# A change to a kernel

A Trainium2 kernel in raw Bass. Each change is traced through the code before it is run; then its result is given, and at the end why.

## The inputs

From the reference program:

~~~python
D_MODEL = 1024
BATCH = 1
SEQ = 256
DEPTH = 2
CHUNK = 64
LEFT_CHUNKS = 8
BAND = (LEFT_CHUNKS + 1) * CHUNK
HEAD_DIM = 64
N_HEADS_A = 8
N_HEADS_C = 8
WIDTH_A = N_HEADS_A * HEAD_DIM
WIDTH_C = N_HEADS_C * HEAD_DIM
POOL_WINDOWS = (2, 4, 8, 16)
N_POOL_GROUPS = 4
POOL_GROUP_DIM = 128
WIDTH_B = N_POOL_GROUPS * POOL_GROUP_DIM
REL_CLIP = 128
N_REL = 2 * REL_CLIP + 1
N_BRANCHES = 3
D_FF = 2816
Q_BLOCK = 128
N_MOD = 9
EPS = 1e-6
NEG_INF = -1e30
SPLIT_SIZES = (WIDTH_A, WIDTH_A, WIDTH_A, WIDTH_B, WIDTH_C, WIDTH_C, WIDTH_C, N_HEADS_C, N_BRANCHES * D_MODEL)
D_IN = sum(SPLIT_SIZES)
SPLIT_POINTS = tuple(int(p) for p in np.cumsum(SPLIT_SIZES)[:-1])
HEADS_PER_GROUP = 8
DILATION_GROUPS = ((128, 1), (512, 4), (2048, 16))
N_GROUPS = len(DILATION_GROUPS)
N_ATTN_HEADS = N_GROUPS * HEADS_PER_GROUP
QKV_WIDTH = N_ATTN_HEADS * HEAD_DIM
ATTN_OUT = HEADS_PER_GROUP * HEAD_DIM
CONV_WIDTH = D_MODEL
CONV_K = 3
NUM_BUCKETS = 32
MAX_DISTANCE = 2048
BLOCK = 128
def setup_inputs(seed=0):
    out = dict(first_inputs(seed))
    for name, value in second_inputs(seed + 1).items():
        if name != "x":
            out[name + "_2"] = value
    return out
def setup_inputs(seed=0):
    import zlib
    import numpy as np
    out = dict(_drawn_inputs(seed))
    spreads = {}
    factors = {'qk_gain': 7.405, 'pool_scale': 3.37}
    for name, (base, spread) in spreads.items():
        noise = np.random.default_rng([zlib.crc32(name.encode()), seed]).standard_normal(out[name].shape)
        drawn = base * np.exp(spread * noise) if base else spread * noise
        out[name] = __import__('jax').numpy.asarray(drawn.astype(out[name].dtype))
    for name, factor in factors.items():
        out[name] = (out[name] * factor).astype(out[name].dtype)
    return out
~~~

## The kernel

This version passes the check below. Parts that the changes do not touch are left out, as marked.

~~~python
from contextlib import ExitStack
import numpy as np
import concourse.bass as bass
from concourse import mybir
F32 = mybir.dt.float32
F32R = mybir.dt.float32r
ALU = mybir.AluOpType
ACT = mybir.ActivationFunctionType
AX_X = mybir.AxisListType.X
P = 128
D = 1024
S = 256
TT = S // P
DEPTH = 2
D_FF = 2816
HEAD = 64
GROUPS2 = 3
REL = 257
TAB = 384
EPS = 1e-6
NEG = -1e30
POOL_W = (2, 4, 8, 16)
SLOTS = 4
RAW = 4
STAGES = [("f", ("a", "b")[layer // 2], "f")[sub] for layer in range(4) for sub in range(3)]
UNITS = {"f": 33, "a": 36, "b": 48}
BLOCKS = (512, 256, 512, 512, 512, 512)
LAST = len(BLOCKS) - 1
PARTS = tuple(c // 256 for c in BLOCKS)
def ffn_units():
    gate, up, down, n = [], [], [], 0
    for i, parts in enumerate(PARTS):
        gate.append(n)
        up.append(n + parts)
        n += 2 * parts
        if i:
            down.append(n)
            n += PARTS[i - 1]
    down.append(n)
    return gate, up, down
GATE, UP, DOWN = ffn_units()
FIRST_COL = tuple(sum(BLOCKS[:i]) for i in range(len(BLOCKS)))
A_Q, A_K, A_V, B_U, C_Q, C_K, C_V, F_LIN, G_LIN = 0, 512, 1024, 1536, 2048, 2560, 3072, 3584, 3592
COLS_A = [("u", B_U), ("gb", G_LIN + D), ("gb", G_LIN + D + 512), ("q", A_Q), ("k", A_K), ("wb", None),
          ("q", C_Q), ("k", C_K), ("v", A_V), ("v", C_V),
          ("g", G_LIN), ("g", G_LIN + 512), ("g", G_LIN + 2 * D), ("g", G_LIN + 2 * D + 512)]
G_A, WA, WC, WO_A = 20, 28, 30, 32
WB = 10
TAKEN_A = [(0, 0), (1, 0), (0, 1), (1, 1), (2, 0), (2, 1), (8, 0), (8, 1), (9, 0), (9, 1),
           (10, 0), (10, 1), (11, 0), (11, 1), (12, 0), (12, 1), (13, 0), (13, 1)]
SUM_HEAD = 3
BANK_A = {0: 0, 1: 2, 2: 0, 3: 2, 4: 0, 6: 2, 7: 0, 8: 2, 9: 0, 10: 0, 11: 0, 12: 0, 13: 0}
PART_A = [0, 1, 2, 3, 4, 6, 7, 8, 9, 10, 11, 12, 13]
QK_A = (3, 4, 6, 7)
QKV2 = 1536
CONV2 = 3 * QKV2
BLOCKS_B = [("gc", CONV2 + 3 * D), ("gc", CONV2 + 3 * D + 512)] + [("v", 2 * QKV2 + 512 * i) for i in range(3)]
CHUNKS_B = ([(n, CONV2 + o + 256 * i) for i in range(4) for n, o in (("cc", D), ("ch", 2 * D))]
            + [("cb", CONV2 + 256 * i) for i in range(4)]
            + [("q", 256 * i) for i in range(6)] + [("k", QKV2 + 256 * i) for i in range(6)])
WCONV, G_B, WATTN, WO_B = 22, 38, 42, 44
TAKEN_B = [(0, 0), (1, 0), (0, 1), (1, 1), (2, 0), (2, 1), (3, 0), (3, 1), (4, 0), (4, 1),
           (5, 0), (5, 1), (6, 0), (6, 1)]
BANK_B = {0: 0, 1: 2, 2: 0, 3: 2, 4: 0, 5: 0, 6: 0}
def chunk_unit(j):
    return 10 + j if j < 12 else 14 + j
HEADS = {"a": 16, "b": 8}
TURNS = {"a": 1, "b": 3}
TURN_STEP, VALUE_STEP = {"a": 2, "b": 1}, {"a": 3, "b": 2}
HALVES_AT = {"f": ((4, 7), (10, 12), (15, 17), (20, 22), (24, 26), (28, 30)),
             "a": ((4, 5), (7, 9), (11, 13), (15, 17), (20, 22), (24, 26)),
             "b": ((4, 5), (8, 10), (14, 16), (26, 28), (30, 32), (34, 36))}
# ... lines 73 to 79 stand in the diff
class Signal:
    def __init__(self, sem, per, start=0):
        self.sem, self.start = sem, start
        self.base = [start + sum(per[k] for k in STAGES[:s]) for s in range(len(STAGES) + 1)]
    def at(self, s, k):
        return self.base[s] + k
def build(nc, t, out):
    ctx = ExitStack()
    with ctx:
        def sb(name, shape, dt=F32):
            return ctx.enter_context(nc.sbuf_tensor(name, shape, dt))
        def ps(name, shape):
            return ctx.enter_context(nc.psum_tensor(name, shape, F32))
        def signal(name, f=0, a=0, b=0, start=0):
            return Signal(ctx.enter_context(nc.semaphore(name)), {"f": f, "a": a, "b": b}, start)
        proj_at = -(-nc.sbuf_base // 32) * 32
        proj = sb("proj", [P, 32, S])
        w_extra = nc.alloc_sbuf_tensor_at("w_extra", [P, 2, 2, 2048], F32R, offset=proj_at)
        x = sb("x", [P, TT, D])
        h = sb("h", [P, 8, 2, S], F32R)
        work = sb("work", [P, TT, D])
        raw = sb("raw", [P, RAW, 2048])
        w_both_at = -(-nc.sbuf_base // 32) * 32
        w_both = sb("w_both", [P, SLOTS, 2, 2048], F32R)
        first_w = nc.alloc_sbuf_tensor_at("first_w", [P, 4, 8, 512], F32, offset=w_both_at)
        ada_sum = sb("ada_sum", [P, 512])
        y_at = -(-nc.sbuf_base // 32) * 32
        y = sb("y", [P, 8, 2, S], F32R)
        probs_odd = nc.alloc_sbuf_tensor_at("probs_odd", [P, 1152], F32, offset=y_at + 4 * 2 * S * 4)
        logits_odd = nc.alloc_sbuf_tensor_at("logits_odd", [P, 768], F32, offset=y_at + (4 * 2 * S + 1152) * 4)
        scale_all = sb("scale_all", [P, D])
        shift_all = sb("shift_all", [P, D])
        gate_all = sb("gate_all", [P, D])
        tok = sb("tok", [P, TT, 1536])
        temp = sb("temp", [P, 1152])
        probs_t = sb("probs_t", [P, 1152])
        bias_at = -(-nc.sbuf_base // 32) * 32
        bias_t = sb("bias_t", [P, 2, 768])
        ada_in_bias = nc.alloc_sbuf_tensor_at("ada_in_bias", [P, 2, 512], F32R, offset=bias_at)
        ada_in_y = nc.alloc_sbuf_tensor_at("ada_in_y", [P, 2, 512], F32R, offset=y_at + 4 * 2 * S * 4)
        const = sb("const", [P, CONSTS])
        params = sb("params", [P, PARAMS])
        seed = sb("seed", [P, 512])
        c_act = sb("c_act", [P, 2, 8])
        squares = sb("squares", [P, TT, 2])
        norms = sb("norms", [P, 3, TT])
        var, root, rstd = norms[:, 0, :], norms[:, 1, :], norms[:, 2, :]
        ones_r = sb("ones_r", [P, 1], F32R)
        head_sq = sb("head_sq", [P, TT, 8])
        head_root = sb("head_root", [P, TT, 8])
        head_rstd = sb("head_rstd", [P, TT, 8])
        eps = sb("eps", [P, 2])
        cum_both = nc.alloc_sbuf_tensor_at("cum_both", [P, S], F32R, offset=bias_at + 4 * S)
        f_raw = bias_t[:, 1, 2 * S:2 * S + 64].rearrange("p (k n) -> p k n", k=8)
        f_val = bias_t[0:8, 1, S:2 * S]
        f_abs = bias_t[0:8, 1, 2 * S:3 * S]
        logf = bias_t[:, 0, 2 * S:3 * S].rearrange("p (t n) -> p t n", t=TT)
        cum_q = bias_t[:, 1, S:S + 16].rearrange("p (t h) -> p t h", t=TT)
        f_both = sb("f_both", [P, 8, 2, 8], F32R)
        f_bias = sb("f_bias", [8, DEPTH])
# ... lines 140 to 227 left out
        ada_used = signal("ada_used", 6, 6, 6)
        ada_high_ready = signal("ada_high_ready", 6, 3, 6)
        ada_split = signal("ada_split", 6, 3, 6)
        mod_ready = signal("mod_ready", 6, 6, 6, 2)
        gain_landed = signal("gain_landed", 16, 16, 16, 16)
        x_ready = signal("x_ready", 4, 4, 4)
        squares_ready = signal("squares_ready", 4, 4, 4)
        var_ready = signal("var_ready", 2, 2, 2)
        root_ready = signal("root_ready", 2, 2, 2)
        normed = signal("normed", 4, 8, 8)
        h_turned = signal("h_turned", 4, 8, 8)
        h_high_ready = signal("h_high_ready", 4, 8, 8)
        h_ready = signal("h_ready", 4, 8, 8)
        chain = signal("chain")
        silu_ready = signal("silu_ready", 12)
        hidden_ready = signal("hidden_ready", 12)
        hidden_turned = signal("hidden_turned", 12)
        hidden_high = signal("hidden_high", 12)
        hidden_split = signal("hidden_split", 12)
        taken = signal("taken", 0, 18, 14)
        side_landed = signal("side_landed", 0, 48, 0)
        pool_d_done = signal("pool_d_done", 0, 1, 0)
        pool_d_ready = signal("pool_d_ready", 0, 4, 0)
        pool_y_done = signal("pool_y_done", 0, 1, 0)
        pool_high = signal("pool_high", 0, 4, 0)
        pool_ready = signal("pool_ready", 0, 4, 0)
        head_squared = signal("head_squared", 0, 8, 0)
        head_summed = signal("head_summed", 0, 8, 0)
        head_rooted = signal("head_rooted", 0, 8, 0)
        head_normed = signal("head_normed", 0, 8, 0)
        head_turned = signal("head_turned", 0, 8, 0)
        qk_ready = signal("qk_ready", 0, 8, 12)
        f_split = signal("f_split", 0, 2, 0)
        f_done = signal("f_done", 0, 1, 0)
        f_ready = signal("f_ready", 0, 1, 0)
        f_abs_ready = signal("f_abs_ready", 0, 1, 0)
        logf_turned = signal("logf_turned", 0, 1, 0)
        logf_ready = signal("logf_ready", 0, 1, 0)
        cum_high = signal("cum_high", 0, 1, 0)
        pick_ready = signal("pick_ready")
        ones_ready = signal("ones_ready")
        step_act = signal("step_act", 0, 2, 0)
        cum_done = signal("cum_done", 0, 2, 0)
        cum_ready = signal("cum_ready", 0, 3, 0)
        copied_c = signal("copied_c", 0, 0, 4)
        conv_in = signal("conv_in", 0, 0, 4)
        conv_ready = signal("conv_ready", 0, 0, 4)
        conv_times = signal("conv_times", 0, 0, 4)
        conv_high = signal("conv_high", 0, 0, 4)
        conv_split = signal("conv_split", 0, 0, 4)
        heads = {"a": 16, "b": 8}
        scores_done = signal("scores_done", 0, 32, 32)
        odd_added = signal("odd_added", 0, 0, 8)
        logits_ready = signal("logits_ready", 0, 32, 16)
        exp_ready = signal("exp_ready", 0, 32, 16)
        probs_ready = signal("probs_ready", 0, 32, 16)
        turned_done = signal("turned_done", 0, 16, 24)
        turned_ready = signal("turned_ready", 0, 16, 24)
        out_done = signal("out_done", 0, 8, 4)
        y_high_ready = signal("y_high_ready", 0, 8, 4)
        y_ready = signal("y_ready", 0, 8, 4)
# ... lines 289 to 295 stand in the diff
        table_landed = signal("table_landed")
        first_landed = [[signal(f"first_landed{q}_{part}") for part in range(2)] for q in range(4)]
        first_shift = signal("first_shift")
        bias_row_landed = signal("bias_row_landed")
        zeros_ready = signal("zeros_ready")
        params_turned = signal("params_turned")
        params_ready = signal("params_ready")
        c_ready = signal("c_ready")
        c_spread = signal("c_spread")
        first_part = signal("first_part")
        first_done = signal("first_done")
        table_ready = signal("table_ready")
        tables_stored = signal("tables_stored")
        result_ready = signal("result_ready")
        result_stored = signal("result_stored")
        ada_cols = [t["w_ada_all"].rearrange("l (k p) n -> l p k n", p=P)[i] for i in range(4)]
        cols4 = lambda a: a.rearrange("(e k p) n -> e p k n", p=P, k=4)
        cols8 = lambda a: a.rearrange("(k p) n -> p k n", p=P)
        rows2 = lambda a: a.rearrange("(c k p) n -> c p k n", p=P, k=2)
        table_store = nc.dram_tensor("table_store", (40, P, TAB), F32, kind="Internal").ap()
        table_rows = bass.AP(tensor=table_store.tensor, offset=P - 1,
                             ap=[[P * TAB, 40], [TAB - 1, P], [1, S]])
        table_groups = [bass.AP(tensor=table_store.tensor, offset=P - 1 + (20 * half + 8) * P * TAB,
                                ap=[[P * TAB, 4], [TAB - 1, P], [4 * P * TAB, 3], [1, S]]) for half in range(2)]
        tables = nc.dram_tensor("tables", (40, TAB), F32, kind="Internal").ap()
        block = ctx.enter_context(nc.Block())
        def unit_source(s, k):
            if s == 0:
                k = {1: 2, 2: 1}.get(k, k)
            layer, l = s // 3, (s // 3) % 2
            if STAGES[s] == "f":
                i = 0 if s % 3 == 0 else 1
                for n in range(len(BLOCKS)):
                    c0, c = FIRST_COL[n], BLOCKS[n]
                    for name, first in (("ffn_gate_all", GATE[n]), ("ffn_up_all", UP[n])):
                        if first <= k < first + PARTS[n]:
                            a = t[name][layer, i][:, c0:c0 + c]
                            return (cols4(a)[k - first], 4) if c == 512 else (cols8(a), 8)
                    if DOWN[n] <= k < DOWN[n] + PARTS[n]:
                        a = t["ffn_down_all"][layer, i][c0:c0 + c, :]
                        return rows2(a)[k - DOWN[n]], 2
            if STAGES[s] == "a":
                if k < WA:
                    name, c0 = COLS_A[k // 2]
                    if name == "wb":
                        return rows2(t["w_branch"][l, 1])[k - WB], 2
                    return cols4(t["w_in"][l][:, c0:c0 + 512])[k % 2], 4
                if k < WC:
                    return rows2(t["w_branch"][l, 0])[k - WA], 2
                if k < WO_A:
                    return rows2(t["w_branch"][l, 2])[k - WC], 2
                return rows2(t["w_out"][l])[k - WO_A], 2
            w_in = t["w_in_2"][l]
            if k < 10:
                c0 = BLOCKS_B[k // 2][1]
                return cols4(w_in[:, c0:c0 + 512])[k % 2], 4
            if k < WCONV or 26 <= k < G_B:
                c0 = CHUNKS_B[k - 10 if k < WCONV else k - 14][1]
                return cols8(w_in[:, c0:c0 + 256]), 8
            if k < 26:
                return rows2(t["w_conv_out_2"][l])[k - WCONV], 2
# ... lines 357 to 371 left out
        for s, kind in enumerate(STAGES):
            for k in range(UNITS[kind]):
                items.append(("unit", s, k, 0))
                items.extend(("half", s, p, part) for p in range(len(ada_pairs(s))) for part in range(2)
                             if HALVES_AT[kind][p][part] == k)
        for m, item in enumerate(items):
            item_of[item] = m
        def raw_of(*item):
            m = item_of[item]
            return raw[:, m % RAW, :], raw_landed[m % RAW].sem, 16 * (m // RAW + 1)
        FIRST_AT = (0, D, 512, D + 512)
        first_bias = [gate_all[0:1, 0:512], temp[0:1, 0:512], gate_all[0:1, 512:1024], temp[0:1, 512:1024]]
        def first_acc(q):
            return acc[:, 512 * q:512 * q + 512]
        @block.sync
        def _(sp):
            def wait_free(m):
                if m < RAW:
                    return
                what, s, k, part = items[m - RAW]
                if what == "unit":
                    sp.wait_ge(low_ready.sem, first_unit[s] + k + 1)
                else:
                    sp.wait_ge(ada_part.sem, ada_part.at(s, 8 * k + 4 * part + 4))
            def load(m):
                what, s, k, part = items[m]
                wait_free(m)
                if what == "unit":
                    src, split = unit_source(s, k)
                else:
                    name, layer, c0 = ada_pairs(s)[k]
                    src, split = ada_cols[layer][:, 4 * part:4 * part + 4, c0:c0 + 512], 4
                    if part == 0:
                        if (s, k) == (0, 0):
                            sp.wait_ge(zeros_ready.sem, 2)
                        else:
                            sp.wait_ge(ada_part.sem, ada_part.at(s, 8 * k - 7))
                        sp.dma_start(seed[0:1, :], t["bias_ada"][layer:layer + 1, c0:c0 + 512]
                                     ).then_inc(seed_landed.sem, 16)
                sp.dma_start(raw[:, m % RAW, :].rearrange("p (k n) -> p k n", k=split), src
                             ).then_inc(raw_landed[m % RAW].sem, 16)
            def load_gain(s):
                sp.wait_ge(normed.sem, normed.at(s, 4))
                sp.dma_start(scale_all[:, :], t["gains"][s + 1, :].partition_broadcast(P)).then_inc(gain_landed.sem, 16)
            sp.dma_start(tok_f[0:PARAMS, 2048:2048 + P], t["rows"]).then_inc(rows_landed.sem, 16)
            sp.dma_start(const[:, :], t["const"]).then_inc(const_landed.sem, 16)
            def first_load(q):
                for part in range(2):
                    c0 = FIRST_AT[q]
                    sp.dma_start(first_w[:, q, 4 * part:4 * part + 4],
                                 ada_cols[0][:, 4 * part:4 * part + 4, c0:c0 + 512]
                                 ).then_inc(first_landed[q][part].sem, 16)
            first_load(0)
            first_load(1)
            sp.dma_start(x[:, :, :], t["x"].rearrange("b (t p) n -> p (b t) n", p=P)).then_inc(x_landed.sem, 16)
            load(0)
            load(1)
            first_load(2)
            first_load(3)
            for m, (what, s, k, part) in enumerate(items):
                if m >= 2:
# ... lines 433 to 445 stand in the diff
            sp.wait_ge(result_stored.sem, 32)
        @block.scalar
        def _(act):
            activate = nc.scalar.activation
            def high(s, k):
                if k >= UNITS[STAGES[s]]:
                    s, k = s + 1, k - UNITS[STAGES[s]]
                if s > 11:
                    return
                n = first_unit[s] + k
                src, landed, count = raw_of("unit", s, k, 0)
                act.wait_ge(landed, count)
                if unit_before[n] is not None:
                    act.wait_ge(used.sem, unit_before[n] + 1)
                elif s and k < 2 and STAGES[s - 1] == "f":
                    wait_used(s - 1, 1)
                elif s and k < 2:
                    act.wait_ge(scores_done.sem, scores_done.at(s, 0))
                    if k:
                        act.wait_ge(acc_taken.sem, acc_taken.at(s, 0))
                elif k >= 2:
                    act.wait_ge(first_done.sem, 2 if k < 4 else 4)
                activate(halves_of[n][0], src, ACT.Copy).then_inc(high_ready.sem, 1)
                for p in splits_behind(s, k):
                    if STAGES[s] == "b" and p == 4:
                        wait_used(s, WCONV + 3)
                    act.wait_ge(ada_used.sem, ada_used.at(s, p))
                    act.wait_ge(ada_part.sem, ada_part.at(s, 8 * p + 8))
                    activate(ada_pieces(s, p)[0], ada_sum[:, :], ACT.Copy).then_inc(ada_high_ready.sem, 1)
            def wait_used(s, k):
                act.wait_ge(used.sem, used.at(s, k + 1))
            def modulate(s, k):
                p = ADA_AT[STAGES[s]].get(k)
                if p is None or p >= len(ada_pairs(s)) or ada_pairs(s)[p][0] == "scale":
                    return
                dst = gate_all if ada_pairs(s)[p][0] == "gate" else shift_all
                act.wait_ge(ada_used.sem, ada_used.at(s, p + 1))
                activate(dst[:, 512 * (p % 2):512 * (p % 2) + 512], ada_bank(s, p), ACT.Copy
                         ).then_inc(mod_ready.sem, 1)
            def square(s, tt, half):
                if s:
                    act.wait_ge(x_ready.sem, x_ready.at(s - 1, 2 * tt + half + 1))
                else:
                    act.wait_ge(x_landed.sem, 16)
                activate(half_of(work, tt, half), half_of(x, tt, half), ACT.Square,
                         accum_out=squares[:, tt, half:half + 1]).then_inc(squares_ready.sem, 1)
            def norm(s, tt):
                square(s, tt, 0)
                square(s, tt, 1)
                act.wait_ge(squares_ready.sem, squares_ready.at(s, 2 * tt + 2))
                act.wait_ge(var_ready.sem, var_ready.at(s, tt + 1))
                activate(root[:, tt:tt + 1], squares[:, tt, 1:2], ACT.Sqrt, scale=1.0 / D,
                         bias=var[:, tt:tt + 1]).then_inc(root_ready.sem, 1)
            def high_of_h(s, tt, half, merged=0):
                act.wait_ge(h_turned.sem, h_turned.at(s, h_count(s, tt, half, merged)))
                activate(h_high[:, 4 * half:4 * half + 4, tokens(tt)], fours(turn_bank(s, tt, half)), ACT.Copy
                         ).then_inc(h_high_ready.sem, 1)
            def early(s):
                if s < 11:
                    high(s + 1, 0)
                    if STAGES[s + 1] == "f":
# ... lines 507 to 511 left out
                root_table()
                norm(s, 0)
                first = 2 if STAGES[s] == "f" else 1
                high(s, first)
                high(s, first + 1)
                for half in range(2):
                    high_of_h(s, 0, half)
                if first == 1:
                    high(s, 3)
                norm(s, 1)
            def ffn(s):
                def silu(n, tt):
                    if tt == 0:
                        act.wait_ge(part_done.sem, part_done.at(s, 2 * n + 1))
                    else:
                        wait_used(s, UP[n] - 1 if s or n else 2)
                    if n:
                        act.wait_ge(hidden_ready.sem, hidden_ready.at(s, 2 * (n - 1) + tt + 1))
                    activate(silu_at(tt, BLOCKS[n]), bank[tt][:, 0:BLOCKS[n]], ACT.Silu).then_inc(silu_ready.sem, 1)
                def high_of_hidden(n, tt):
                    act.wait_ge(hidden_turned.sem, hidden_turned.at(s, 2 * n + tt + 1))
                    if n >= 2:
                        wait_used(s, DOWN[n - 2] + PARTS[n - 2] - 1)
                    c = BLOCKS[n]
                    first = 4 * (n % 2)
                    activate(y_high[:, first:first + c // P, tokens(tt)], fours(bank[2 + tt][:, 0:c]), ACT.Copy
                             ).then_inc(hidden_high.sem, 1)
                silu(0, 0)
                if s:
                    for half in range(2):
                        high_of_h(s, 1, half)
                high(s, 4)
                silu(0, 1)
                high(s, 5)
                high_of_hidden(0, 0)
                high(s, 6)
                high(s, 7)
                for n in range(1, LAST + 1):
                    for k in range(GATE[n], UP[n]):
                        if k == GATE[n]:
                            if n == 1:
                                high_of_hidden(0, 1)
                            else:
                                high_of_hidden(n - 1, 0)
                                high_of_hidden(n - 1, 1)
                        if k == UP[n] - 1:
                            silu(n, 0)
                            silu(n, 1)
                        high(s, k + 4)
                    for k in range(UP[n], DOWN[n - 1] + (PARTS[n - 1] if n < LAST else 0)):
                        modulate(s, k)
                        high(s, k + 4)
                high_of_hidden(LAST, 0)
                high_of_hidden(LAST, 1)
                early(s)
            def evacuate(s, j, tt, table, dst, func=ACT.Copy):
                activate(dst, bank[(BANK_A if STAGES[s] == "a" else BANK_B)[j] + tt][:, :], func
                         ).then_inc(taken.sem, 1)
            def bias_load(s, i):
                src = table_groups[i // 4][i % 4] if STAGES[s] == "b" else table_rows[(s // 3) % 2 * 20 + i]
                dst = bias_t[:, i % 2, :]
# ... lines 573 to 579 stand in the diff
                for half, logits in enumerate(logit_places(STAGES[s], i)):
                    c = 2 * (i % 2) + half
                    act.wait_ge(logits_ready.sem, logits_ready.at(s, 2 * i + half + 1))
                    activate(logits, logits, ACT.Exp, bias=neg_top[:, c:c + 1], accum_out=total[:, c:c + 1]
                             ).then_inc(exp_ready.sem, 1)
                if i + 2 < 8:
                    bias_load(s, i + 2)
            def sigmoid(s, k):
                g = proj_f[:, 4096 + 2048 * k:6144 + 2048 * k]
                act.wait_ge(taken.sem, taken.at(s + 1, 0))
                activate(g, g, ACT.Sigmoid).then_inc(gates_ready.sem, 1)
            def attention(s, copy_gate, gates_from):
                kind = STAGES[s]
                wide, turns, count = {"a": P, "b": 3 * P}[kind], TURNS[kind], HEADS[kind]
                def out_pair(tile):
                    act.wait_ge(out_done.sem, out_done.at(s, tile + 1))
                    activate(y_high[:, tile, :], small[:, S:2 * S], ACT.Copy).then_inc(y_high_ready.sem, 1)
                for i in range(count + TURN_STEP[kind] + 1):
                    pair_at = i - VALUE_STEP[kind] - 1
                    if pair_at >= 0 and pair_at % 2 == 0:
                        out_pair(pair_at // 2)
                    m = i - TURN_STEP[kind]
                    if 0 <= m < count:
                        for part in range(turns):
                            n = turns * m + part
                            w = 3 * wide // turns
                            act.wait_ge(turned_done.sem, turned_done.at(s, n + 1))
                            activate(turned_place(kind, m)[:, w * part:w * part + w], turned[n % 2][:, 0:w], ACT.Copy
                                     ).then_inc(turned_ready.sem, 1)
                    if i < count and (kind, i) != ("b", 0):
                        exps(s, i)
                    if (kind, i) == ("a", count + 1):
                        sigmoid(s, 0)
                    if i % 4 == 3 and i < count:
                        copy_gate(i // 4, 0)
                    if i % 2 == 0 and 0 < i <= count:
                        if i % 4 == 0:
                            copy_gate(i // 4 - 1, 1)
                        high(s, gates_from + i // 2 - 1 + 4)
            def end_of_mixer(s, first_out):
                high(s, first_out + 2)
                for half in range(2):
                    high_of_h(s, 0, half, 4)
                high(s, first_out + 3)
                early(s)
                for half in range(2):
                    high_of_h(s, 1, half, 4)
            def mixer_a(s):
                l = (s // 3) % 2
                u = lambda tt: tok[:, tt, 512:1024]
                def squares_of_heads(i, tt):
                    j = QK_A[i]
                    if tt == 0:
                        act.wait_ge(part_done.sem, part_done.at(s, PART_A.index(j) + 1))
                    else:
                        wait_used(s, 2 * j + 1)
                    if i:
                        act.wait_ge(head_summed.sem, head_summed.at(s, 2 * (i - 1) + tt + 1))
                    activate(temp[:, 512 * tt:512 * tt + 512], bank[BANK_A[j] + tt][:, :], ACT.Square
                             ).then_inc(head_squared.sem, 1)
                def roots_of_heads(i, tt):
# ... lines 641 to 831 left out
        def _(dve):
# ... lines 833 to 839 left out
            def low(s, k, with_sums=True):
                if k >= UNITS[STAGES[s]]:
                    s, k = s + 1, k - UNITS[STAGES[s]]
                if s > 11:
                    return
                n = first_unit[s] + k
                dve.wait_ge(high_ready.sem, n + 1)
                tensor(halves_of[n][1], raw_of("unit", s, k, 0)[0], halves_of[n][0].bitcast(F32), ALU.subtract
                       ).then_inc(low_ready.sem, 1)
                for p in splits_behind(s, k):
                    high_part, low_part = ada_pieces(s, p)
                    dve.wait_ge(ada_high_ready.sem, ada_high_ready.at(s, split_number(s, p)))
                    tensor(low_part, ada_sum[:, :], high_part.bitcast(F32), ALU.subtract).then_inc(ada_split.sem, 1)
                if with_sums:
                    sums(s, k)
# ... lines 855 to 877 left out
            def scale_ready(s, k):
                p = ADA_AT[STAGES[s]].get(k)
# ... lines 880 to 929 left out
            def begin(s):
                update(s - 1, 0, 0)
                update(s - 1, 0, 1)
                if s < 12 and STAGES[s - 1] != "f":
                    low(s, 1)
                norm(s, 0)
                if s < 12:
                    first = 2 if STAGES[s] == "f" else 1
                    low(s, first)
                    low_of_h(s, 0, 0)
                    low_of_h(s, 0, 1)
                    if first == 1:
                        low(s, 2)
                update(s - 1, 1, 0)
                update(s - 1, 1, 1)
                if s < 12:
                    low(s, 3)
                norm(s, 1)
            def early(s, between=None):
                if s < 11:
                    low(s + 1, 0)
                if between:
                    between()
                if s < 11:
                    if STAGES[s + 1] == "f":
                        low(s + 1, 1)
            def ffn(s):
                def product(n, tt):
                    c = BLOCKS[n]
                    dve.wait_ge(silu_ready.sem, silu_ready.at(s, 2 * n + tt + 1))
                    if tt == 0:
                        dve.wait_ge(part_done.sem, part_done.at(s, 2 * n + 2))
                    else:
                        wait_used(s, UP[n] + PARTS[n] - 1)
                    tensor(hidden_at(tt, c), silu_at(tt, c), bank[2 + tt][:, 0:c], ALU.mult
                           ).then_inc(hidden_ready.sem, 1)
                def low_of_hidden(n, tt):
                    c = BLOCKS[n]
                    dst = slice(4 * (n % 2), 4 * (n % 2) + c // P)
                    dve.wait_ge(hidden_high.sem, hidden_high.at(s, 2 * n + tt + 1))
                    tensor(y_low[:, dst, tokens(tt)], fours(bank[2 + tt][:, 0:c]),
                           y_high[:, dst, tokens(tt)].bitcast(F32), ALU.subtract).then_inc(hidden_split.sem, 1)
                if s:
                    for half in range(2):
                        low_of_h(s, 1, half)
                product(0, 0)
                low(s, 4)
                if s == 0:
                    product(0, 1)
                    low_of_hidden(0, 0)
                    low(s, 5)
                    low(s, 6)
                    low(s, 7, with_sums=False)
                    low_of_hidden(0, 1)
                    sums(s, 7)
                else:
                    low(s, 5)
                    low_of_hidden(0, 0)
                    product(0, 1)
                    low(s, 6)
                    low(s, 7)
                for n in range(1, LAST + 1):
                    for k in range(GATE[n], DOWN[n - 1] + (PARTS[n - 1] if n < LAST else 0)):
                        if k == GATE[n]:
                            if n > 1:
# ... lines 995 to 1006 stand in the diff
                early(s, lambda: scale_ready(s, DOWN[LAST]))
            def attention(s, gates_from):
                kind = STAGES[s]
                groups, ago, count, values = {"a": 1, "b": GROUPS2}[kind], TURN_STEP[kind], HEADS[kind], VALUE_STEP[kind]
                grouped = lambda a: a.rearrange("p (g n) -> p g n", g=groups)
                def out_pair(tile):
                    dve.wait_ge(y_high_ready.sem, y_high_ready.at(s, tile + 1))
                    tensor(y_low[:, tile, :], small[:, S:2 * S], y_high[:, tile, :].bitcast(F32), ALU.subtract
                           ).then_inc(y_ready.sem, 1)
                def logits(m):
                    forget = m >= 8
                    if m >= 2:
                        dve.wait_ge(turned_done.sem, turned_done.at(s, TURNS[kind] * (m - 1)))
                    if not forget:
                        dve.wait_ge(bias_landed[m % 2].sem, bias_landed[m % 2].at(s, 16 * (m // 2 + 1)))
                    if kind == "a" and not forget:
                        linked(nc.vector.memset(bias_t[0:HEAD, m % 2, 192:256], NEG))
                    for half, (score, logit) in enumerate(zip(score_places(kind, m), logit_places(kind, m))):
                        c = 2 * (m % 2) + half
                        dve.wait_ge(scores_done.sem, scores_done.at(s, 4 * m + 4 if kind == "b" else
                                                                    2 * (m - m % 2) + 4))
                        if forget:
                            bias = causal[:, 128:256] if half == 0 else causal[:, 0:256]
                            linked(fused(out=logit, in0=score, scalar=cum_q[:, half, m - 8:m - 7], in1=bias,
                                         op0=ALU.add, op1=ALU.add))
                        else:
                            bias = grouped(bias_t[:, m % 2, 0:groups * S])
                            if half == 0:
                                bias = bias[:, :, 128:256]
                            if kind == "b" and m % 2:
                                tensor(grouped(logit)[:, 1, :], odd_scores[half], bias[:, 1, :], ALU.add
                                       ).then_inc(odd_added.sem, 1)
                                linked(tensor(grouped(logit)[:, 0:3:2, :], score[:, 0:3:2, :],
                                              bias[:, 0:3:2, :], ALU.add))
                                dve.wait_ge(odd_added.sem, odd_added.at(s, m + half))
                            else:
                                linked(tensor(grouped(logit), score if kind == "b" else grouped(score), bias, ALU.add))
                        nc.vector.tensor_reduce(neg_top[:, c:c + 1], logit, AX_X, ALU.max, negate=True
                                                ).then_inc(logits_ready.sem, 1)
                def normalize(m):
                    for half, logit in enumerate(logit_places(kind, m)):
                        c = 2 * (m % 2) + half
                        dve.wait_ge(exp_ready.sem, exp_ready.at(s, 2 * m + half + 1))
                        linked(nc.vector.reciprocal(share[:, c:c + 1], total[:, c:c + 1]))
                        nc.vector.tensor_scalar(logit, logit, share[:, c:c + 1], None, ALU.mult
                                                ).then_inc(probs_ready.sem, 1)
                def begin_heads():
                    logits(0)
                    if kind == "a":
                        return
                    normalize(0)
                def heads():
                    for i in range(count + ago + 1):
                        pair_at = i - values - 1
                        pair = pair_at // 2 if pair_at >= 0 and pair_at % 2 == 0 else None
                        if kind == "b" and pair is not None:
                            out_pair(pair)
                        if 0 < i < count:
                            logits(i)
                        if kind == "a" and i == 1:
# ... lines 1067 to 1071 left out
                        if i % 2 and i <= count + 1:
                            low(s, gates_from + (i - 1) // 2 + 3)
# ... lines 1074 to 1091 left out
            def mixer_a(s):
# ... lines 1093 to 1110 left out
                for k in range(4):
                    low(s, k + 4)
                for k in range(4, G_A):
# ... lines 1114 to 1160 left out
                    if k == 18:
                        low(s, k + 4, with_sums=False)
# ... lines 1163 to 1165 left out
                    else:
                        low(s, k + 4)
# ... lines 1168 to 1175 left out
                low(s, WO_A)
# ... lines 1177 to 1179 left out
                low(s, WO_A + 1)
                low_of_h(s, 0, 0, 4)
                low(s, WO_A + 2)
# ... lines 1183 to 1185 left out
                low(s, WO_A + 3)
                low(s + 1, 0)
                for half in range(2):
                    low_of_h(s, 1, half, 4)
            def mixer_b(s):
# ... lines 1191 to 1217 left out
                for k in range(4):
                    low(s, k + 4)
# ... lines 1220 to 1222 left out
                for k in range(4, G_B):
# ... lines 1224 to 1236 left out
                    if k < G_B - 1:
                        low(s, k + 4)
# ... lines 1239 to 1245 left out
                low(s, WO_B + 2)
# ... lines 1247 to 1249 left out
                low(s, WO_B + 3)
                low(s + 1, 0)
# ... lines 1252 to 1293 left out
            low(0, 0)
# ... lines 1295 to 1302 left out
            low(0, 1)
# ... lines 1304 to 1307 left out
            low(0, 2)
            low_of_h(0, 0, 1)
            normed_half(0, 1, 1)
            low(0, 3)
# ... lines 1312 to 1318 left out
        def _(pe):
# ... lines 1320 to 1375 left out
            def ada(s, k):
                p = ADA_AT[STAGES[s]].get(k)
# ... lines 1378 to 1386 left out
                if STAGES[s] == "f":
                    block_now = max(n for n in range(LAST + 1) if GATE[n] < k)
# ... lines 1389 to 1408 left out
            def ffn(s):
                def gate(n, tt, part):
                    if n and part == 0:
                        pe.wait_ge(silu_ready.sem, silu_ready.at(s, 2 * (n - 1) + tt + 1))
                        if tt == 1:
                            mod_wait(s, sum(k < GATE[n] for k in ADA_AT["f"]))
                    k = GATE[n] + part if s or n else 2 * part
# ... lines 1416 to 1427 left out
                def down(n, part, tt, halves=(0, 1)):
# ... lines 1429 to 1431 left out
                    row_unit(s, DOWN[n] + part, tt, y, (first, first + 1), start=n == 0 and part == 0,
                             last=n == LAST and part == PARTS[n] - 1, halves=halves)
# ... lines 1434 to 1468 left out
                for n in range(1, LAST + 1):
# ... lines 1470 to 1478 left out
                    if n == LAST:
# ... lines 1480 to 1486 left out
                down(LAST - 1, 0, 0)
                turn_hidden(LAST, 0)
                down(LAST - 1, 1, 0)
                turn_hidden(LAST, 1)
                down(LAST, 0, 0)
                ada(s, DOWN[LAST])
                down(LAST, 1, 0)
                down(LAST - 1, 0, 1)
                down(LAST - 1, 1, 1)
                down(LAST, 0, 1)
                turn_next(s)
                down(LAST, 1, 1)
# ... lines 1499 to 1614 left out
            def mixer_a(s):
                def block(j, part, tt, fresh=False, first_row=0, end=None):
                    if part == 0 and j in (6, 7, 8, 9):
                        pe.wait_ge(qk_ready.sem, qk_ready.at(s, 2 * (j - 6) + tt + 1))
                    elif part == 0 and j >= 2:
                        before = {2: 0, 3: 1, 4: 2}.get(j, j - 1)
# ... lines 1621 to 1884 left out
~~~

## The check

Each version is built for the chip and then run in the instruction-level simulator with its race detector on. The run must end, and the outputs must be finite and agree with the reference within bounds. A version can fail by a data race, a semaphore race, a deadlock, NaN or inf, wrong values, a read of memory that it has not written, or a refusal by the build. The simulator fills memory that was never written with NaN and refuses most reads of bytes that still belong to an earlier tile.

## Change 1, to the kernel above

~~~diff
--- before.py
+++ after.py
@@ -73,7 +73,8 @@
 ADA_AT = {"f": {7: 0, 12: 1, 17: 2, 22: 3, 27: 4, 31: 5},
           "a": {4: 0, 8: 1, 12: 2, 16: 3, 19: 4, 29: 5},
           "b": {5: 0, 9: 1, 15: 2, 28: 3, 32: 4, 36: 5}}
-TABLES_IN = (0, 3)
+TABLES_AT = {0: {12: 0, 21: 4}, 2: {12: 20, 21: 24}, 3: {12: 8, 21: 12}, 5: {12: 16, 21: 28}, 6: {12: 32, 21: 36}}
+TABLES_BEFORE = {1: (0,), 4: (2,), 7: (3, 5), 10: (5, 6)}
 SPLIT = {"f": (0, 1, 2, 3, 4, 5), "a": (1, 2, 3), "b": (0, 1, 2, 3, 4, 5)}
 QKG, POOLS, CONVW, CVEC, PARAMS = 0, 8, 16, 64, 80
 ID, UPTO, ONES, CAUSAL, CONSTS = 0, 128, 256, 384, 640
@@ -289,7 +290,7 @@
         bias_landed = [signal(f"bias_landed{i}", 0, 64, 64) for i in range(2)]
         gates_ready = signal("gates_ready", 0, 2, 1)
         acc_taken = signal("acc_taken", 0, 12, 8)
-        table_stored = signal("table_stored")
+        table_stored = {s: signal(f"table_stored{s}") for s in TABLES_AT}
         rows_landed = signal("rows_landed")
         const_landed = signal("const_landed")
         x_landed = signal("x_landed")
@@ -433,13 +434,13 @@
                     load(m)
                 if what == "unit" and k == 10 and s < 12:
                     load_gain(s)
-                if what == "unit" and s in TABLES_IN and k in (12, 15, 18, 21, 24):
+                if what == "unit" and k in TABLES_AT.get(s, ()):
                     if s == 0 and k == 12:
                         sp.wait_ge(tables_stored.sem, 64)
-                    first_table = 20 * (s // 3) + 4 * (k // 3 - 4)
+                    first_table = TABLES_AT[s][k]
                     sp.dma_start(table_store[first_table:first_table + 4],
                                  tables[first_table:first_table + 4].unsqueeze(1).to_broadcast([4, P, TAB])
-                                 ).then_inc(table_stored.sem, 16)
+                                 ).then_inc(table_stored[s].sem, 16)
             for tt in range(TT):
                 sp.wait_ge(result_ready.sem, 2 * tt + 2)
                 sp.dma_start(out[0, P * tt:P * tt + P, :], work[:, tt, :]).then_inc(result_stored.sem, 16)
@@ -573,7 +574,8 @@
                 dst = dst.rearrange("p (g n) -> p g n", g=3) if STAGES[s] == "b" else dst[:, 0:S]
                 act.dma_start(dst, src).then_inc(bias_landed[i % 2].sem, 16)
             def first_biases(s):
-                act.wait_ge(table_stored.sem, 160 if STAGES[s] == "b" else 80 * ((s // 3) % 2 + 1))
+                for stored_in in TABLES_BEFORE[s]:
+                    act.wait_ge(table_stored[stored_in].sem, 32)
                 for i in range(2):
                     bias_load(s, i)
             def exps(s, i):
@@ -995,12 +997,12 @@
                                 low_of_hidden(n - 1, 0)
                             if s or n > 1:
                                 low_of_hidden(n - 1, 1)
-                            if s in TABLES_IN and n == LAST:
+                            if s in TABLES_AT and n == LAST:
                                 sums(s, k + 3)
                         if k == DOWN[n - 1] - 1:
                             product(n, 0)
                             product(n, 1)
-                        low(s, k + 4, with_sums=s not in TABLES_IN or k + 1 != GATE[LAST])
+                        low(s, k + 4, with_sums=s not in TABLES_AT or k + 1 != GATE[LAST])
                         scale_ready(s, k)
                 low_of_hidden(LAST, 0)
                 low_of_hidden(LAST, 1)
~~~

### Trace

1. The hunks, in order.
 - Constants: `TABLES_IN` becomes `TABLES_AT` (stage, unit, first table) and `TABLES_BEFORE` (mixer stage, storing stages).
 - `table_stored`: one semaphore becomes five, keyed 0, 2, 3, 5, 6.
 - Sync queue: the broadcasts from `tables` to DRAM `table_store` move to units 12 and 21 of five stages.
 - `first_biases`: the threshold on one semaphore becomes a wait for 32 on each stage listed.
 - Vector `ffn`: the `sums` postponed past `GATE[LAST]` now applies to stages 0, 2, 3, 5, 6 rather than 0 and 3.

2. Stage numbers. `STAGES` expands to 0 f, 1 a, 2 f, 3 f, 4 a, 5 f, 6 f, 7 b, 8 f, 9 f, 10 b, 11 f. The five keys of `TABLES_AT` are all f stages, each with 33 units, so units 12 and 21 exist in each. The keys of `TABLES_BEFORE` are 1, 4, 7, 10, exactly the mixers, so there is no missing key.

3. Is every table still written once? Each DMA writes four tables. Stage 0 writes 0-3 and 4-7. Stage 2 writes 20-23 and 24-27. Stage 3 writes 8-11 and 12-15. Stage 5 writes 16-19 and 28-31. Stage 6 writes 32-35 and 36-39. The union is 0-39 with no repeat. The old form gave `20 * (s // 3) + 4 * (k // 3 - 4)` = 0, 4, 8, 12, 16 at stage 0 and 20 to 36 at stage 3, the same set. Complete.

4. Is the source `tables` ready? `if s == 0 and k == 12: sp.wait_ge(tables_stored.sem, 64)` is still reached before the first broadcast, since `TABLES_AT[0]` contains 12. All later broadcasts are issued by the same sequencer after that wait. That line closes the source side.

5. Semaphores. Each new semaphore receives two increments of 16, so 32 is the full count of both DMAs and no other increment can meet it. Stage 5's is waited for at 7 and 10, which is harmless as nothing resets it. Is the semaphore total a problem? The printed signals come to roughly 90 semaphores before the change, and four are added. The Trainium skill's overview gives 256 per NeuronCore. Some of those are reserved, and the left-out declarations are in under 90 lines that also hold other definitions; little danger.

6. Reads by the a mixers. `table_rows[(s // 3) % 2 * 20 + i]` with `i` 0-7. At s=1 this is 0-7, written in stage 0, and `TABLES_BEFORE[1] = (0,)` waits for both writes. At s=4, `4 // 3 % 2` is 1, so 20-27, written in stage 2, and `(2,)` covers them. A row's highest element is 127 + 127*383 + 255 = 49023, below P*TAB = 49152, so a read stays inside its own table. Stages 2 and 3 write 20-27 and 8-15, which stage 1 never reads. Both a mixers are ordered.

7. Reads by the b mixers. `table_groups[i // 4][i % 4]` starts at table `20 * half + 8`, steps one table for `i % 4`, and has three groups at `[4 * P * TAB, 3]`. The expression does not depend on `s`, so stages 7 and 10 read the same tables.
 - i=0: half 0, tables 8, 12, 16.
 - i=3: tables 11, 15, 19.
 - i=4: half 1, tables 28, 32, 36.
 - i=7: tables 31, 35, 39.
 Stage 7 therefore reads 8-19 and 28-39 in full.

8. Does `TABLES_BEFORE[7] = (3, 5)` cover that set? Stage 3 gives 8-15. Stage 5 gives 16-19 and 28-31. Tables 32-39 come from stage 6, whose semaphore is named only in `10: (5, 6)`. At stage 7 no wait on `table_stored[6]` takes place in `first_biases`. The old line waited for 160, all ten DMAs, so this cover has been lost.

9. Does a later line supply it? Loads for i=4..7 come from `if i + 2 < 8: bias_load(s, i + 2)` in `exps`, at i=2..5. The printed lines of `bias_load` form `src` and `dst` and issue `act.dma_start(dst, src).then_inc(bias_landed[i % 2].sem, 16)`; they hold no wait. The unchanged lines of `exps` wait for `logits_ready`, which follows the bias addition and score matmuls, none of which consumes a table store's completion.

10. Could indirect order suffice? The stage 6 stores are issued on the sync queue at units 12 and 21, and later unit loads on that queue are waited for by Scalar through `raw_landed`. That orders Scalar after the issue of the stores. The Trainium skill's DMA page says completion is not FIFO per issuing engine, that a DMA reading bytes an earlier DMA writes can see stale data even on the same queue, and that the completion semaphore is the ordering available. The loads of `raw` carry their own semaphores, and none is `table_stored[6]`. The bias read is moreover issued from a different queue. In time the stores probably finish well before stage 7, so values would likely be right, but the write of tables 32-39 and its read at s=7, i=4 (tables 32 and 36) stay unordered. This is a DRAM read-after-write pair without an edge.

11. At stage 10 the waits are 5 and 6. Stage 3's tables 8-15 are needed too, but Scalar already waited for `table_stored[3]` at stage 7 in its own program order. That one closes.

12. The Vector hunk. The printed unit counts give GATE = 0, 4, 8, 13, 19, 25. At k=24, `low(s, 28, with_sums=False)` runs, and at k=25 with n=5 `sums(s, 28)` runs after `low_of_hidden(3, 0)` and `(3, 1)`. So one `sums` is postponed by two instructions and none is dropped or doubled. Could this close a cycle in stages 2, 5, 6? `hidden_high` for block 3 comes from Scalar at k=25, after its `high(s, 28)`. Should `high(s, 28)` wait in `splits_behind` for sums not yet issued, a cycle would form; that function's body is left out. Stage 3, a non-zero f stage, already runs this order with the same `HALVES_AT["f"]` and `SPLIT["f"]`, and `ada_high_ready` allots every f stage 6 increments, so the pair structure visible is equal. Nothing printed separates stages 2, 5 or 6 here.

13. Sync stalls. Removing the broadcasts at units 15, 18 and 24 adds no wait, and the new ones have none beyond step 4. No deadlock comes from this hunk.

14. Weighing. Coverage of tables, counts, the a mixers and the postponed `sums` hold. The missing wait for stage 6 at mixer stage 7 is present on every schedule: the tables 32-39 stores and the b bias loads from i=4 have no completion edge. The forecast is a data race on `table_store` in DRAM, met at the fifth bias load of stage 7. The remaining doubt is whether the detector counts later waited loads on the sync queue as ordering earlier stores.

Verdict before the run: it fails with a data race (chance of passing: 9 in 100).

### Result

The version passed the check. It also gave the right result on a Trainium2 chip.

## Why change 1 passed

A near version failed with a semaphore race:

~~~text
SemaphoreRace: Activation (I-2627) waits for semaphore $175 table_stored >= 64, which can be met by SP (I-321) (incremented it to 48), SP (I-352) (incremented it to 64) and also by SP (I-427) (incremented it to 80), SP (I-458) (incremented it to 96): on hardware the wait may pass after either.
~~~

From that version to this one:

~~~diff
--- before.py
+++ after.py
@@ -75,5 +75,5 @@
           "b": {5: 0, 9: 1, 15: 2, 28: 3, 32: 4, 36: 5}}
 TABLES_AT = {0: {12: 0, 21: 4}, 2: {12: 20, 21: 24}, 3: {12: 8, 21: 12}, 5: {12: 16, 21: 28}, 6: {12: 32, 21: 36}}
-TABLES_BEFORE = {1: 2, 4: 4, 7: 7, 10: 10}
+TABLES_BEFORE = {1: (0,), 4: (2,), 7: (3, 5), 10: (5, 6)}
 SPLIT = {"f": (0, 1, 2, 3, 4, 5), "a": (1, 2, 3), "b": (0, 1, 2, 3, 4, 5)}
 QKG, POOLS, CONVW, CVEC, PARAMS = 0, 8, 16, 64, 80
@@ -291,5 +291,5 @@
         gates_ready = signal("gates_ready", 0, 2, 1)
         acc_taken = signal("acc_taken", 0, 12, 8)
-        table_stored = signal("table_stored")
+        table_stored = {s: signal(f"table_stored{s}") for s in TABLES_AT}
         rows_landed = signal("rows_landed")
         const_landed = signal("const_landed")
@@ -441,5 +441,5 @@
                     sp.dma_start(table_store[first_table:first_table + 4],
                                  tables[first_table:first_table + 4].unsqueeze(1).to_broadcast([4, P, TAB])
-                                 ).then_inc(table_stored.sem, 16)
+                                 ).then_inc(table_stored[s].sem, 16)
             for tt in range(TT):
                 sp.wait_ge(result_ready.sem, 2 * tt + 2)
@@ -575,5 +575,6 @@
                 act.dma_start(dst, src).then_inc(bias_landed[i % 2].sem, 16)
             def first_biases(s):
-                act.wait_ge(table_stored.sem, 16 * TABLES_BEFORE[s])
+                for stored_in in TABLES_BEFORE[s]:
+                    act.wait_ge(table_stored[stored_in].sem, 32)
                 for i in range(2):
                     bias_load(s, i)
~~~

The near version counted every store on one `table_stored`. Stage 4's wait for 64 was meant for the stores of stages 0 and 2, but stage 3's two stores (80, 96 in the message) are ordered neither after that wait nor after the increments it counts, and could also meet it. The message reports this: their increments too can meet the wait. Now `.then_inc(table_stored[s].sem, 16)` gives each storing stage its own semaphore, and `act.wait_ge(table_stored[stored_in].sem, 32)` asks for its whole total of two increments. The kernel before the change waited for 80 or 160, totals after stage 0's or all ten stores.

The weakest place is stage 7. It reads tables 32-39, stored in stage 6, yet `TABLES_BEFORE` lists only stages 3 and 5. Later weight loads on the same SP queue cover it. Each fills 128 partitions, so by the Trainium skill's DMA page it uses all 16 engines. Its increments are strongly ordered writes that land after every earlier write of their engine. Scalar waits for the full count through `act.wait_ge(landed, count)` in `high`, for stage 6 units loaded after the store at unit 21, before stage 7's fifth bias load. Whether the detector credits the same edge, the pass does not show.

The trace in hindsight. Step 10 went wrong. It saw the later loads and Scalar's waits, then dismissed them because "none is `table_stored[6]`" and completion is "not FIFO per issuing engine". It did not ask how many engines those loads use. The printed `raw[:, m % RAW, :]` destination and the `p`-first sources both have 128 in their slowest dimension, so k = 16. The page's counterexample is a later k = 1 DMA; the same passage says an increment lands only after that engine's earlier writes, across queues. Steps 8 and 9 were right that neither `first_biases` at stage 7 nor the printed lines of `bias_load` wait on `table_stored[6]`. Step 14 was wrong to infer from this, with step 10, that there is no completion edge at all, and so was its forecast of a data race.

Step 12 named the wrong block: at `GATE[LAST]`, n = 5 and `low_of_hidden(n - 1, ...)` is block 4, not 3; its finding of no added hang stands with the pass. Step 5 did reach the real risk of the semaphore split, that no other increment can meet 32.

To carry over. When a change drops a direct wait on a DMA, check whether the reader waits for the full count of a later DMA on the same queue that uses every engine the earlier one used. When stores of several stages share one semaphore, check that each later store's increment is ordered after the wait for a partial total or after the increments which that wait counts.
